# A change to a kernel

A Trainium2 kernel in raw Bass. Each change is traced through the code before it is run; then its result is given, and at the end why.

## The inputs

From the reference program:

~~~python
D_MODEL = 1024
BATCH = 1
SEQ = 512
DEPTH = 1
GRID_W = 64
CTX_LEN = 256
N_MIXERS = 4
D_FF = 4 * D_MODEL
N_MOD = 6
EPS = 1e-6
CONV_W = 3
HG_HEAD_DIM = 128
HG_HEADS = D_MODEL // HG_HEAD_DIM
HG_CHUNK = 32
S5_GROUP = 16
S5_GROUPS = D_MODEL // S5_GROUP
S5_STATE = 64
S5_DT_MIN = 1e-3
S5_DT_MAX = 1e-1
NA_HEADS = 16
NA_HEAD_DIM = D_MODEL // NA_HEADS
NA_ROWS = 8
NA_COLS = 16
NA_STRIP = 2 * NA_COLS
DEPTH_2 = 2
N_ATTN_HEADS = 8
HEAD_DIM = D_MODEL // 16
ATTN_DIM = N_ATTN_HEADS * HEAD_DIM
Q_BLOCK = 128
FORGET_BIAS_MEAN = 3.0
POOL_WINDOWS = (2, 4, 8, 16)
N_POOL_GROUPS = len(POOL_WINDOWS)
POOL_GROUP_DIM = D_MODEL // 8
POOL_DIM = N_POOL_GROUPS * POOL_GROUP_DIM
EVEN_IN_DIM = 3 * ATTN_DIM + N_ATTN_HEADS + POOL_DIM
EVEN_MIX_DIM = ATTN_DIM + POOL_DIM
CONV_DIM = D_MODEL
CONV_WIDTH = 31
D_FF_2 = 2816
FFN_CONV_WIDTH = 3
N_EVEN = (DEPTH_2 + 1) // 2
N_ODD = DEPTH_2 // 2
_drawn_inputs = setup_inputs
def setup_inputs(seed=0):
    out = dict(first_inputs(seed))
    for name, value in second_inputs(seed + 1).items():
        if name != "x":
            out[name + "_2"] = value
    return out
def setup_inputs(seed=0):
    import zlib
    import numpy as np
    out = dict(_drawn_inputs(seed))
    spreads = {}
    factors = {'norm_gains': 3.136,
     'even_q_norm_g_2': 6.268,
     'even_k_norm_g_2': 4.957,
     'odd_dw_b_2': 3.386,
     'odd_ln_b_2': 6.951,
     'ffn_conv_b_2': 3.341,
     'odd_norm_g_2': 3.405,
     'odd_ln_g_2': 3.218}
    for name, (base, spread) in spreads.items():
        noise = np.random.default_rng([zlib.crc32(name.encode()), seed]).standard_normal(out[name].shape)
        drawn = base * np.exp(spread * noise) if base else spread * noise
        out[name] = jnp.asarray(drawn.astype(out[name].dtype))
    for name, factor in factors.items():
        out[name] = (out[name] * factor).astype(out[name].dtype)
    return out
~~~

## The kernel

This version passes the check below. Parts that the changes do not touch are left out, as marked.

~~~python
from contextlib import ExitStack
import concourse.bass as bass
from concourse import mybir
F32 = mybir.dt.float32
F32R = mybir.dt.float32r
ALU = mybir.AluOpType
ACT = mybir.ActivationFunctionType
AX = mybir.AxisListType
ds = bass.ds
P = 128
T = 512
TB = T // P
D = 1024
DC = D // P
F1 = 4 * D
F2 = 2816
NG = F2 // P
HEADS, DH = 8, 64
WINDOWS = (2, 4, 8, 16)
WINDOW_STEPS = sum(w.bit_length() - 1 + w - 1 for w in WINDOWS)
TAPS = 31
PADU = TAPS - 1
TAPS_PE = (0, 3, 4, 4, 4, 5, 9, 13)
TAPS_ADD = (10, 10, 10, 10, 10, 10, 9, 7)
TAPS_EARLY = 10
TAPS_DVE = tuple(TAPS - a - b for a, b in zip(TAPS_PE, TAPS_ADD))
RING = 6
POOL_SUMS = 4
EPS = 1e-6
UW = 256
MASKED = 1e30
LN_EXP, SILU, SIGMOID = "natural_log_exp_and_others", "silu_and_others", "sigmoid_and_others"
U_SCIN, U_SCOUT, U_MLP = 0, 12, 16
U_EVEN = U_MLP + 32
U_EOUT = U_EVEN + 8
U_PW1 = U_EOUT + 4 + 34
U_PW2 = U_PW1 + 8
U_FFN = (U_EOUT + 4, U_PW2 + 4)
U_END = U_FFN[1] + 34
GROUPS = ((0, 4, 8), (4, 4, 8), (8, 3, 6))
ROWS, TILE_ROWS = {}, []
# ... lines 42 to 52 left out
VT = len(TILE_ROWS)
TILE_COL = [sum(TILE_ROWS[:t]) for t in range(VT)]
S_EPS, S_BF, S_CS, S_MOD, S_DUMP = 0, 1, 2, 10, 58
S_MN, S_RS, S_RR = 112, 120, 128
S_GS0, S_MG0, S_GS1, S_MG1, S_Q8, S_RT = 66, 74, 82, 90, 98, 100
ST_X0, ST_Y0, ST_X1, ST_Y1, ST_X2, ST_F0, ST_X3, ST_F1 = range(8)
def summed(a):
    return (a // 2 + 1, (a + 1) // 2) if a < 8 else (a - 3, 4)
def window_mods(u):
    first = 8 + u + (u + 2) // 3
    return range(first, first + (2 if u % 3 == 0 else 1))
def scaled_tap(n, k):
    return sum(TAPS_ADD[:n]) + k
def added_tap(n, k):
    return scaled_tap(n, k) - n - 1
SUMMED_BY_PE = (ST_X1, ST_X2)
def summed_before(stat):
    return stat - sum(other < stat for other in SUMMED_BY_PE)
ROOT_LATE = (ST_X2, ST_F0, ST_F1)
def program(nc, i, out):
    ctx = ExitStack()
    with ctx:
        base = (nc.sbuf_base + 63) // 64 * 64
        def at(name, kib, shape, dt=F32):
            return nc.alloc_sbuf_tensor_at(name, shape, dt, offset=base + int(kib * 1024))
        def sem(name):
            return ctx.enter_context(nc.semaphore(name))
        X = at("X", 0, [P, DC, T])
        XH = at("XH", 16, [P, DC, T], F32R)
        XL = at("XL", 32, [P, DC, T], F32R)
        OT = at("OT", 16, [P, TB, T])
        PS = at("PS", 24, [P, 4, T])
        HH = at("HH", 48, [P, 8, T], F32R)
        HL = at("HL", 64, [P, 8, T], F32R)
        VROW = at("VROW", 48, [P, VT, P])
        CR = at("CR", 48, [97, HEADS, T])
        UP = at("UP", 64, [P, 4, 16 + T])
        PA = at("PA", 72.5, [P, 2, 16 + T])
        RAW = at("RAW", 80, [P, 2, 8, UW])
        WH = at("WH", 96, [P, 2, 8, UW], F32R)
        WL = at("WL", 112, [P, 2, 8, UW], F32R)
        Y = at("Y", 128, [P, DC, T])
        XROW = at("XROW", 128, [P, TB, D])
        QK = at("QK", 128, [P, 8, T])
        UPAD = at("UPAD", 128, [P, DC, PADU + T])
        VCOL = at("VCOL", 145, [P, sum(TILE_ROWS)])
        MACC = at("MACC", 148.5, [P, 6 * D])
        SQT = at("SQT", 148.5, [P, 8, T])
        V = at("V", 164.5, [P, TB, T])
        CV = at("CV", 148.5, [P, DC, T])
        ARAW = at("ARAW", 172.5, [P, 2, 8, UW])
        FRAW = at("FRAW", 172.5, [P, 8, P])
        FH = at("FH", 176.5, [P, 8, P], F32R)
        FL = at("FL", 180.5, [P, 8, P], F32R)
        DG = at("DG", 172.5, [P, 2, max(TAPS_PE), P])
        PIVOT = at("PIVOT", 186.5, [P, T])
        CP = at("CP", 48, [P, 8, T])
        PRD = at("PRD", 64, [P, RING, T])
        SQS = at("SQS", 76, [P, T])
        WP = at("WP", 184.5, [P, 4, P])
        QS = at("QS", 172.5, [97, 2, T])
        KS = at("KS", 176.5, [97, 2, T])
        PR = at("PR", 180.5, [P, 2, T])
        PT = at("PT", 188.5, [P, 2, T])
        TA = at("TA", 188.5, [P, 2, T])
        TF = at("TF", 192.5, [P, 2, T])
        CA = at("CA", 188.5, [8, 2, 256 + T])
        ZP = at("ZP", 196.5, [P, 2, 2 + T])
        R = at("R", 200.75, [P, T])
        SQ = at("SQ", 202.75, [P, T])
        IDENT = at("IDENT", 204.75, [P, P])
        ONES = at("ONES", 205.25, [P, P])
        BD = at("BD", 205.75, [P, P])
        MASK = at("MASK", 206.25, [P, P])
        small = at("small", 206.75, [P, 136])
        PS_ = ctx.enter_context(nc.psum_tensor("PSUM", [P, 8, T], F32))
        ST_BANK, COL_BANK = 4, 5
        S_BANKS = (2, 3, 6, 7)
        TURN_BANKS, LAST_BANKS = (6, 7, 4, 5), (2, 3, 6, 7)
        TAP_BANKS, SUM_BANK, SQUARE_BANK = ((4, 5), (6, 7)), 4, 5
        def col(name, k=0, n=1):
            t, r = ROWS[name]
            return VCOL[:, ds(k + (TILE_COL[t] + r), n)] if not isinstance(k, int) else \
                VCOL[:, TILE_COL[t] + r + k:TILE_COL[t] + r + k + n]
        def sc_(k, n=1):
            return small[:, k:k + n]
# ... lines 139 to 145 left out
        s_const, s_const0 = sem("constants_ready"), sem("constants_cleared")
        s_xt, s_xe, s_vt, s_ve = sem("x_turned"), sem("x_copied"), sem("vectors_turned"), sem("vectors_copied")
# ... lines 148 to 169 left out
        a_ot, a_h = sem("attn_out_turned"), sem("attn_out_hi")
        g_s, g_u, g_v, g_o, g_d, g_m = (sem("conf_" + x) for x in
                                        ("sigmoid", "input", "tap", "scaled_sum_added", "diagonals", "taps_pe"))
        g_p, g_a, g_x, g_z, g_n, g_c, g_k = (sem("conf_" + x) for x in
                                             ("scaled_taps", "scaled_taps_added", "chunk", "first_chunks_centred",
                                              "first_mean", "first_mean_copied", "minus_mean_weights"))
# ... lines 176 to 183 left out
        def wview(name, layer=0):
            return i[name][layer].rearrange("(k p) n -> p k n", p=P)
        @block.sync
        def _(sp):
            def load(u, j, w, c0, k0=0, kn=8):
                if not (isinstance(u, int) and u < 2):
                    sp.wait_ge(s_lo, u * 2 - 2)
                sp.dma_start(RAW[:, j, 0:kn, :], w[:, k0:k0 + kn, ds(c0, UW)]).then_inc(s_raw[j], 16)
            def load_mod(a):
                if a in (3, 5, 7, 9):
                    sp.wait_ge(s_ap, summed(a - 2)[1])
                elif a >= 2:
                    sp.wait_ge(s_ad, summed(a - 2)[0])
                sp.dma_start(ARAW[:, a % 2], ada[:, :, a * UW:a * UW + UW]).then_inc(s_ar[a % 2], 16)
            ada = wview("ada_w")
            x_rows = i["x"][0].rearrange("(b p) d -> p b d", p=P)
            def rows(name, ap, n):
                t, r = ROWS[name]
                sp.dma_start(VROW[r:r + n, t, :], ap).then_inc(s_vin if t else s_vin0, 16)
            def r128(ap):
                return ap.rearrange("(r p) -> r p", p=P)
# ... lines 205 to 209 left out
            load_mod(1)
            sp.dma_start(XROW[:, :, :], x_rows).then_inc(s_xin, 16)
            rows("even_norm", r128(i["even_norm_g_2"][0]), 8)
            rows("odd_norm", r128(i["odd_norm_g_2"][0]), 8)
# ... lines 214 to 273 left out
            def feed_forward(layer):
                up, down = wview("ffn_w_up_2", layer), wview("ffn_w_down_2", layer)
                u = U_FFN[layer]
                for first, steps, kn in GROUPS:
                    with sp.Fori(0, steps) as it:
                        load(it * 2 + u, 0, up, it * UW + first * UW)
                        load(it * 2 + (u + 1), 1, up, it * UW + (F2 + first * UW))
                    u += 2 * steps
                    with sp.Fori(0, 2) as it:
                        for j in range(2):
                            load(it * 2 + (u + j), j, down, it * (2 * UW) + j * UW, 2 * first, kn)
                    u += 4
# ... lines 286 to 297 left out
            for n in range(3):
                sp.wait_ge(s_yc, 2 * n + 4)
                sp.dma_start(rows_out[:, :, n * UW:n * UW + UW], XROW[:, :, n * UW:n * UW + UW]).then_inc(s_out, 16)
            for b in range(TB):
                sp.wait_ge(s_ya, b + 1)
                sp.dma_start(out[0, b * P:b * P + P, 3 * UW:D], XROW[:, b, 3 * UW:D]).then_inc(s_out, 16)
            sp.wait_ge(s_out, 16 * (3 + TB))
        @block.gpsimd
        def _(pool):
            for m, v in ((IDENT, 0.0), (ONES, 1.0), (BD, 0.0), (MASK, 0.0)):
                pool.memset(m[:, :], v).then_inc(s_const0, 1)
            pool.memset(sc_(S_EPS), EPS).then_inc(s_const, 1)
            pool.wait_ge(s_const0, 4)
            pool.affine_select(out=IDENT[:, :], in_=IDENT[:, :], compare_op=ALU.not_equal, fill=1.0, base=0,
                               pattern=[[-1, P]], channel_multiplier=1).then_inc(s_const, 1)
            pool.affine_select(out=MASK[:, :], in_=MASK[:, :], compare_op=ALU.is_ge, fill=MASKED, base=0,
                               pattern=[[-1, P]], channel_multiplier=1).then_inc(s_const, 1)
            for h in range(2):
                pool.wait_ge(s_const, 3 + h)
                pool.memset(BD[h * DH:h * DH + DH, h * DH:h * DH + DH], 1.0).then_inc(s_const, 1)
            pool.wait_ge(s_const, 5)
            pool.memset(ZP[:, :, 0:1], 0.0).then_inc(s_const, 1)
            pool.wait_ge(s_const, 6)
            pool.memset(ZP[:, :, T + 1:T + 2], 0.0).then_inc(s_const, 1)
            pool.wait_ge(s_mm, U_MLP + 32)
# ... lines 323 to 334 left out
                    pool.tensor_tensor(dst, src[:, lo:], src[:, lo - have:16 + T - have], ALU.add).then_inc(e_w, 1)
                    src, have, step = PA[:, step % 2, :], 2 * have, step + 1
            for g, w in enumerate(WINDOWS):
                for t in range(w - 1):
                    pool.wait_ge(e_w, step)
                    pool.tensor_scalar(PS[:, g, t:t + 1], PS[:, g, t:t + 1], float(w) / (t + 1), 0.0,
                                       ALU.mult, ALU.add).then_inc(e_w, 1)
                    step += 1
            pool.wait_ge(a_s, 8 * (HEADS // 2))
            pool.memset(MASK[:, :], -1.0 / P).then_inc(g_k, 1)
            def add_scaled(n):
                for k in range(1, TAPS_ADD[n]):
                    before = added_tap(n, k)
                    pool.wait_ge(g_p, scaled_tap(n, k) + 1)
                    if before:
                        pool.wait_ge(g_a, before)
                    pool.tensor_tensor(CP[:, n, :], CP[:, n, :], PRD[:, before % RING, :], ALU.add).then_inc(g_a, 1)
            def add_sums(n):
                pool.wait_ge(g_x, n + 1)
                pool.wait_ge(n_p, n - 1)
                pool.tensor_tensor(SQ[:, :], SQ[:, :], CV[:, n, :], ALU.add).then_inc(n_p, 1)
                pool.wait_ge(n_q, n + 1)
                pool.wait_ge(n_b, n - 1)
                pool.tensor_tensor(SQS[:, :], SQS[:, :], TA[:, n % 2, :], ALU.add).then_inc(n_b, 1)
# ... lines 359 to 361 left out
            pool.wait_ge(g_c, 1)
            pool.tensor_tensor(CP[:, 0, :], CV[:, 0, :], PIVOT[:, :], ALU.add).then_inc(g_z, 1)
            pool.tensor_tensor(CV[:, 1, :], CV[:, 1, :], PIVOT[:, :], ALU.add).then_inc(g_z, 1)
            add_scaled(4)
            pool.wait_ge(g_z, 2)
            pool.tensor_tensor(SQ[:, :], CP[:, 0, :], CV[:, 1, :], ALU.add).then_inc(n_p, 1)
            pool.wait_ge(n_q, 2)
            pool.tensor_tensor(SQS[:, :], TA[:, 0, :], TA[:, 1, :], ALU.add).then_inc(n_b, 1)
# ... lines 370 to 376 left out
        def _(act):
            def hi_half(u, j, half, kn=8):
                if half == 0:
                    if not (isinstance(u, int) and u < 2):
                        act.wait_ge(s_mm, u - 1)
                    act.wait_ge(s_raw[j], (u - j) * 8 + 16)
                    if isinstance(u, int) and U_PW1 <= u < U_PW2:
                        act.wait_ge(s_gate[j], (u - U_PW1 - j) * 8 + 16)
                a, b = (0, 4) if half == 0 else (4, kn)
                act.activation(WH[:, j, a:b, :], RAW[:, j, a:b, :], ACT.Copy).then_inc(s_hi, 1)
            def prep_late(u):
                hi_half(u, 1, 0)
                hi_half(u, 1, 1)
            def square(stat, m, src):
                q = 8 * stat + m
                act.wait_ge(s_xu, q + 1)
                if m_at_least(m, 2):
                    if stat in SUMMED_BY_PE:
                        act.wait_ge(s_sqp, 7 * SUMMED_BY_PE.index(stat) + m - 1)
                    else:
                        act.wait_ge(s_sqa, m + (9 * summed_before(stat)))
                act.activation(TF[:, m % 2 if isinstance(m, int) else 0, :], src, ACT.Square).then_inc(s_sqr, 1)
            def m_at_least(m, n):
                return not isinstance(m, int) or m >= n
            def rms(stat, scale):
                act.wait_ge(s_ss, stat + 1)
                act.activation(R[:, :], PS_[:, ST_BANK, :], ACT.Ln, bias=sc_(S_EPS), scale=scale).then_inc(s_ln, 1)
                act.wait_ge(s_ln, stat + 1)
                act.activation(R[:, :], R[:, :], ACT.Exp, scale=-0.5).then_inc(s_r, 1)
            def split_shift(m, gs, sh):
                for c in range(DC):
                    act.wait_ge(sp_t, 8 * m + c + 1)
                    act.activation(TF[:, c % 2, :], TA[:, c % 2, :], ACT.Identity, scale=sc_(gs + c),
                                   bias=sc_(sh + c)).then_inc(sp_y, 1)
                    act.wait_ge(sp_y, 8 * m + c + 1)
                    act.activation(XH[:, c, :], TF[:, c % 2, :], ACT.Copy).then_inc(sp_h, 1)
            def split(m, gain, k):
                for c in range(DC):
                    act.wait_ge(sp_t, 8 * m + c + 1)
                    act.activation(XH[:, c, :], TA[:, c % 2, :], ACT.Copy, scale=col(gain, k + c)).then_inc(sp_h, 1)
            def split_unscaled(stat, c, gain, k):
                act.wait_ge(s_xu, 8 * stat + c + 1)
                act.activation(XH[:, c, :], X[:, c, :], ACT.Copy, scale=col(gain, k + c)).then_inc(sp_g, 1)
            act.wait_ge(s_ve, 1)
            act.activation(sc_(S_CS, 8), col("c", 0, 8), ACT.Silu).then_inc(s_cs, 1)
# ... lines 422 to 518 left out
            def decay_rows(n):
                act.wait_ge(e_cr, 32)
                act.wait_ge(a_qk, 2 * n + 2)
                act.activation(QS[64:65, n % 2, :], CR[64:65, n, :], ACT.Copy).then_inc(a_row, 1)
                act.activation(KS[96:97, n % 2, :], CR[96:97, n, :], ACT.Copy).then_inc(a_row, 1)
            decay_rows(0)
            decay_rows(1)
            for s in range(4 * HEADS + 2):
# ... lines 527 to 533 left out
                if s >= 2:
                    k, n = s - 2, ((s - 2) % 4 + 1) * P
                    act.wait_ge(a_t, k + 1)
                    if k >= 2:
                        act.wait_ge(a_o, k - 1)
                    act.activation(PT[:, k % 2, 0:n], PS_[:, 4 + k % 2, 0:n], ACT.Copy).then_inc(a_tc, 1)
                if s % 4 == 1 and 5 <= s < 4 * HEADS - 4:
                    decay_rows(s // 4 + 1)
            for c in range(4):
                act.wait_ge(a_ot, 16)
                act.activation(HH[:, c, :], PS_[:, c, :], ACT.Copy).then_inc(a_h, 1)
            for g in range(4):
                act.wait_ge(s_pm, g + 1)
                act.activation(HH[:, 4 + g, :], PS_[:, 4 + g, :], ACT.Copy, scale=col("pool_scale", g)).then_inc(e_ph, 1)
            def out_window(stat, u, n, gain, k):
                for c in range(2):
                    split_unscaled(stat, n + c, gain, k)
                    square(stat, n + c, X[:, n + c, :])
                hi_half(u + 2, u % 2, 0)
                hi_half(u + 2, u % 2, 1)
# ... lines 554 to 556 left out
            def turned_copy(nth, n):
                b = nth % 2 * 2
                act.wait_ge(s_yt, nth + 1)
                act.activation(XROW[:, b:b + 2, n * UW:n * UW + UW],
                               PS_[:, TURN_BANKS[nth % 4], :].rearrange("p (b n) -> p b n", b=2), ACT.Copy
                               ).then_inc(s_yc, 1)
            def feed_forward(layer, next_stat):
# ... lines 564 to 566 left out
                for first, steps, kn in GROUPS:
                    with act.Fori(0, steps) as it:
                        for j, half in ((0, 0), (1, NG)):
                            hi_half(it * 2 + (u + 2 + j), j, 0)
                            for c in range(2):
# ... lines 572 to 575 left out
                                act.activation(TA[:, c, :], ZP[:, c, 2:T + 2], ACT.Identity,
                                               scale=col(f"fw{layer}2", it * 2 + (half + 2 * first + c)),
                                               bias=col(f"fb{layer}", it * 2 + (half + 2 * first + c))).then_inc(f_t, 1)
                            hi_half(it * 2 + (u + 2 + j), j, 1)
                            for c in range(2):
# ... lines 581 to 583 left out
                                else:
                                    act.wait_ge(f_p, it * 2 + (t0 // 2 + 2 * first + c + 1))
                                    act.activation(HH[:, ds(it * 2 + c, 1), :], TF[:, c:c + 1, :], ACT.Copy).then_inc(f_h, 1)
                    u += 2 * steps
                    last = first + steps == 11
# ... lines 589 to 612 left out
            def square_chunk(n):
                if n < 2:
                    act.wait_ge(g_z, n + 1)
                else:
                    act.wait_ge(g_x, n + 1)
                    if n <= POOL_SUMS + 2:
                        act.wait_ge(n_b, max(1, n - 2))
                    else:
                        act.wait_ge(n_s, n - POOL_SUMS - 2)
                act.activation(TA[:, n % 2, :], CV[:, n, :] if n else CP[:, 0, :], ACT.Square).then_inc(n_q, 1)
            act.preload_act_table_set(SIGMOID)
            for n in range(DC):
                j = n % 2
                act.wait_ge(s_mm, U_PW1 + n + 1)
                if n >= 2:
                    act.wait_ge(g_u, n - 1)
                act.activation(TF[:, j, :], PS_[:, 2 * j + 1, :], ACT.Sigmoid).then_inc(g_s, 1)
                hi_half(U_PW1 + n + 2, j, 0)
                hi_half(U_PW1 + n + 2, j, 1)
                if n >= 3:
                    act.wait_ge(g_m, n - 2)
                for k in range(TAPS_PE[n]):
                    act.activation(DG[:, j, k, :], IDENT[:, :], ACT.Copy,
                                   scale=col("dw_w0", 8 * (TAPS - TAPS_PE[n] + k) + n)).then_inc(g_d, 1)
                if n == 2:
                    act.wait_ge(g_n, 1)
                    act.activation(PIVOT[:, :], PS_[:, TAP_BANKS[0][0], :], ACT.Copy).then_inc(g_c, 1)
                if n == DC - 1:
                    square_chunk(5)
                act.wait_ge(g_u, n + 1)
                for k in range(TAPS_ADD[n]):
                    if n == DC - 1 and k == 5:
# ... lines 645 to 667 left out
            for c in range(DC):
# ... lines 669 to 673 left out
                act.wait_ge(n_a, c + 1)
                act.activation(HH[:, c, :], TF[:, c % 2, :], ACT.Copy).then_inc(n_h, 1)
            act.preload_act_table_set(LN_EXP)
            for u in range(U_PW2, U_PW2 + 4):
# ... lines 678 to 684 left out
        def _(dve):
            tt, stt = dve.tensor_tensor, dve.scalar_tensor_tensor
            def lo_half(u, j, half, kn=8):
                dve.wait_ge(s_hi, u * 2 + (half + 1))
                a, b = (0, 4) if half == 0 else (4, kn)
                tt(WL[:, j, a:b, :], RAW[:, j, a:b, :], WH[:, j, a:b, :].bitcast(F32), ALU.subtract).then_inc(s_lo, 1)
            def prep_late(u):
                lo_half(u, 1, 0)
                lo_half(u, 1, 1)
            def clear_sum(stat):
                dve.memset(SQ[:, :], 0.0).then_inc(s_sqa, 1)
            def add_square(stat, m):
                dve.wait_ge(s_sqr, 8 * stat + m + 1)
                dve.wait_ge(s_sqa, 9 * summed_before(stat) + 1 + m)
                tt(SQ[:, :], SQ[:, :], TF[:, m % 2, :], ALU.add).then_inc(s_sqa, 1)
            def banks(j, c):
                return PS_[:, 2 * j + c, :]
            def mod_unit(a):
                dve.wait_ge(s_ar[a % 2], 16 * (a // 2 + 1))
                dst = MACC[:, a * UW:a * UW + UW]
                for k in range(8):
                    w, s = ARAW[:, a % 2, k, :], sc_(S_CS + k)
                    if k == 0:
                        dve.tensor_scalar(dst, w, s, None, ALU.mult).then_inc(s_as, 1)
                        continue
                    dve.wait_ge(s_as, 7 * (summed(a)[0] - 1) + k)
                    stt(dst, w, s, dst, ALU.mult, ALU.add).then_inc(s_as if k < 7 else s_ad, 1)
            def split(m, gs=None, gain=None, k=0):
                dve.wait_ge(s_r, (ST_X0, ST_X1, ST_X3)[m] + 1)
                def scaled(c):
                    tt(TA[:, c % 2, :], X[:, c, :], R[:, :], ALU.mult).then_inc(sp_t, 1)
# ... lines 716 to 728 left out
            def lo_unscaled(stat, c, gain, k):
                dve.wait_ge(sp_g, 8 * ROOT_LATE.index(stat) + c + 1)
                stt(XL[:, c, :], X[:, c, :], col(gain, k + c), XH[:, c, :].bitcast(F32), ALU.mult, ALU.subtract
                    ).then_inc(s_x, 1)
            def post_norm(stat, nth, gate, gain=None):
                dve.wait_ge(s_r, stat + 1)
                def scaled(c):
                    tt(TA[:, c % 2, :], Y[:, c, :], R[:, :], ALU.mult).then_inc(s_pn, 1)
# ... lines 737 to 926 left out
            def scaled_head(n):
                lo, hi, pair = n % 2 * DH, n % 2 * DH + DH, n // 2
                if n >= 2:
                    dve.wait_ge(a_s, 4 * n - 4)
                stt(QS[0:DH, n % 2, :], QK[lo:hi, pair, :], small[lo:hi, S_Q8:S_Q8 + 1], SQT[lo:hi, pair, :],
                    ALU.mult, ALU.mult).then_inc(a_qk, 1)
                stt(KS[0:DH, n % 2, :], QK[lo:hi, pair + 4, :], col("k_g")[lo:hi, :], SQT[lo:hi, pair + 4, :],
                    ALU.mult, ALU.mult).then_inc(a_qk, 1)
# ... lines 935 to 1020 left out
            def pw1_window(n):
                j = n % 2
                dve.wait_ge(s_mm, U_PW1 + n + 1)
                dve.wait_ge(g_s, n + 1)
                tt(UPAD[:, n, PADU:], PS_[:, 2 * j, :], TF[:, j, :], ALU.mult).then_inc(g_u, 1)
                dve.wait_ge(g_u, n + 1)
                dve.tensor_copy(sc_(S_DUMP), sc_(S_EPS)).then_inc(s_ev, 1)
                lo_half(U_PW1 + n + 2, j, 0)
                lo_half(U_PW1 + n + 2, j, 1)
            def taps(n):
                done, single = sum(TAPS_DVE[:n]), n == DC - 1
                a, b = (PS_[:, bank, :] for bank in TAP_BANKS[n % 2])
                for tap in range(TAPS_DVE[n]):
                    if tap == TAPS_EARLY and n + 1 < DC:
                        pw1_window(n + 1)
                    src, w = UPAD[:, n, tap:tap + T], col("dw_w0", 8 * tap + n)
                    if tap == 0:
                        dve.tensor_scalar(b, src, w, col("dw_b", n), ALU.mult, ALU.add).then_inc(g_v, 1)
                        continue
                    if tap == 1 and n == 0:
                        dve.tensor_scalar(a, src, w, None, ALU.mult).then_inc(g_v, 1)
                        continue
                    if tap == 1 and not single:
                        dve.wait_ge(g_m, n)
                    if single:
                        dve.wait_ge(g_v, done + tap)
                    elif tap >= 2:
                        dve.wait_ge(g_v, done + (tap - 1))
                    acc = a if tap % 2 and not single else b
                    stt(acc, src, w, acc, ALU.mult, ALU.add).then_inc(g_v, 1)
                dve.wait_ge(g_v, done + TAPS_DVE[n])
                dve.wait_ge(g_a, added_tap(n, TAPS_ADD[n]))
                tt(CP[:, n, :], b, CP[:, n, :], ALU.add).then_inc(g_o, 1)
                dve.wait_ge(g_o, n + 1)
                if single:
                    dve.wait_ge(g_m, n)
                tt(CV[:, n, :], a, CP[:, n, :], ALU.add).then_inc(g_x, 1)
            dve.wait_ge(s_zero, 5)
            pw1_window(0)
# ... lines 1060 to 1064 left out
            def chunk(c):
                return CV[:, c, :] if c else CP[:, 0, :]
            def centred(c):
                stt(chunk(c), PS_[:, SUM_BANK, :], -1.0 / D, chunk(c), ALU.mult, ALU.add).then_inc(n_c, 1)
            def normed(c):
                dve.wait_ge(n_c, c + 1)
                tt(chunk(c), chunk(c), R[:, :], ALU.mult).then_inc(n_t, 1)
# ... lines 1072 to 1089 left out
            for b in range(TB):
                dve.wait_ge(s_yr, b + 1)
                tt(XROW[:, b, 3 * UW:D], PS_[:, LAST_BANKS[b], 0:UW], XROW[:, b, 3 * UW:D], ALU.add).then_inc(s_ya, 1)
        @block.tensor
        def _(pe):
            def product(u, j, mh, ml, kn=8, ready=None, base_=0, stat=None):
                if not (isinstance(u, int) and u < 2):
                    pe.wait_ge(s_ev, u - 1)
                for k in range(kn):
                    if k == 0 or k == 4:
                        pe.wait_ge(s_lo, u * 2 + (k // 4 + 1))
                    pe.wait_ge(ready, base_ + k + 1)
                    if stat is not None and k == 5:
                        channel_sum(stat)
                    for c in range(2):
                        wh, wl = (w[:, j, k, c * P:c * P + P] for w in (WH, WL))
                        o = PS_[:, 2 * j + c, :]
                        pe.matmul(o, wh, mh[:, k, :], start=(k == 0), stop=False)
                        pe.matmul(o, wh, ml[:, k, :], start=False, stop=False)
                        mm = pe.matmul(o, wl, mh[:, k, :], start=False, stop=(k == kn - 1))
                mm.then_inc(s_mm, 1)
            def x_units(u0, n, base_):
                with pe.Fori(0, n // 2) as it:
                    for j in range(2):
                        product(it * 2 + (u0 + j), j, XH, XL, 8, s_x, base_)
            def h_units(u0, n, base_, kn=8):
                with pe.Fori(0, n // 2) as it:
                    for j in range(2):
                        product(it * 2 + (u0 + j), j, HH, HL, kn, s_h, base_)
            def keep_busy(n, bank=7):
                for _ in range(n):
                    pe.matmul(PS_[:, bank, :], IDENT[:, :], VCOL[:, 0:T], start=True, stop=True)
            def channel_sum(stat):
                pe.wait_ge(s_sqa, 9 * summed_before(stat) + 9)
                if stat:
                    pe.wait_ge(s_r, stat)
                pe.matmul(PS_[:, ST_BANK, :], ONES[:, :], SQ[:, :], start=True, stop=True).then_inc(s_ss, 1)
            def square_to_sum(stat, m):
                pe.wait_ge(s_sqr, 8 * stat + m + 1)
                pe.matmul(PS_[:, ST_BANK, :], ONES[:, :], TF[:, m % 2, :], start=(m == 0), stop=(m == DC - 1)
                          ).then_inc(s_sqp if m < DC - 1 else s_ss, 1)
            def channel_sum_of_squares(stat):
                pe.wait_ge(s_r, stat)
                for m in range(DC):
                    square_to_sum(stat, m)
            def mod_product(a):
                pe.wait_ge(s_ar[a % 2], 16 * (a // 2 + 1))
                pe.wait_ge(s_cs, 1)
                for n in range(2):
                    for k in range(8):
                        mm = pe.matmul(PS_[:, COL_BANK, 2 * a + n:2 * a + n + 1], ARAW[:, a % 2, k, n * P:n * P + P],
                                       sc_(S_CS + k), start=(k == 0), stop=(k == 7))
                mm.then_inc(s_ap, 1)
            pe.wait_ge(s_const, 7)
            pe.wait_ge(s_vin0, 16 * 4)
            for t in range(VT):
                n = TILE_ROWS[t]
                if t == 1:
                    pe.wait_ge(s_vin, 16 * (7 + 4 + 2 + 8))
                if t >= 2:
                    pe.wait_ge(s_ve, t - 1)
                pe.transpose(PS_[:, 6 + t % 2, 0:n], VROW[0:n, t, :], IDENT[0:n, 0:n]).then_inc(s_vt, 1)
                if t == 0:
                    pe.wait_ge(s_xin, 16)
                    for c in range(DC):
                        if c >= 4:
                            pe.wait_ge(s_xe, c - 3)
                        for b in range(TB):
                            tr = pe.transpose(PS_[:, c % 4, b * P:b * P + P], XROW[:, b, c * P:c * P + P], IDENT[:, :])
                        tr.then_inc(s_xt, 1)
                    mod_product(1)
                    channel_sum(ST_X0)
            for a in (3, 5, 7):
                mod_product(a)
            pe.wait_ge(s_ad, 4)
            for n in (0, 1, 4, 5, 8, 9, 12, 13):
                mm = pe.matmul(PS_[:, COL_BANK, n:n + 1], MACC[:, n * P:n * P + P], ONES[:, 0:1], start=True, stop=True)
            mm.then_inc(s_ac, 1)
            pe.wait_ge(s_xe, 8)
            pe.wait_ge(s_ve, VT)
# ... lines 1170 to 1172 left out
            for u in range(12, 16):
                if u == 14:
                    pe.wait_ge(s_ad, 20)
                    pe.wait_ge(s_sm, 1)
                    for n in range(16, 48):
                        mm = pe.matmul(PS_[:, COL_BANK, n:n + 1], MACC[:, n * P:n * P + P], ONES[:, 0:1], start=True,
                                       stop=True)
                    mm.then_inc(s_ac, 1)
                product(u, u % 2, HH, HL, 8, s_h, 0)
            keep_busy(2)
# ... lines 1183 to 1196 left out
            for k in range(8):
# ... lines 1198 to 1204 left out
                if k == 7:
                    mm.then_inc(s_f, 1)
                for c in range(2):
                    wh, wl = (w[:, 0, k, c * P:c * P + P] for w in (WH, WL))
# ... lines 1209 to 1212 left out
                if k == 7:
                    mm.then_inc(s_mm, 1)
                square_to_sum(ST_X2, k)
            product(U_EVEN + 1, 1, XH, XL, 8, s_x, 16)
            pe.wait_ge(s_r, ST_X2 + 1)
            for b in range(TB):
                mm = pe.matmul(PS_[:, ST_BANK, b:b + 1], R[0:1, b * P:b * P + P], ONES[0:1, 0:1], start=True, stop=True)
            mm.then_inc(s_rt, 1)
            for j in range(2):
                product(U_EVEN + 2 + j, j, XH, XL, 8, s_x, 16)
            def head_sums(n0):
                for n in (n0, n0 + 1):
                    pe.wait_ge(e_sq, n + 1)
                    if n >= 2:
                        pe.wait_ge(e_ln, n - 1)
                    pe.matmul(PS_[:, 6 + n % 2, :], BD[:, :], SQT[:, n, :], start=True, stop=True).then_inc(s_hn, 1)
            for j in range(2):
                u = U_EVEN + 4 + j
                pe.wait_ge(s_ev, u - 1)
                pe.wait_ge(s_lo, 2 * u + 2)
                for b in range(TB):
                    o = PS_[:, 2 * j + b // 2, b % 2 * UW:b % 2 * UW + UW]
                    for k in range(8):
# ... lines 1236 to 1238 left out
                        mm = pe.matmul(o, xh, WL[:, j, k, :], start=False, stop=(k == 7))
                mm.then_inc(s_mm, 1)
                head_sums(2 * j)
            for j in range(2):
# ... lines 1243 to 1250 left out
            for s in range(4 * HEADS + 3):
                if s < 4 * HEADS:
                    h, qb, n = s // 4, s % 4, (s % 4 + 1) * P
                    pe.wait_ge(a_qk, 2 * h + 2)
                    pe.wait_ge(a_row, 2 * h + 2)
                    if s >= 4:
                        pe.wait_ge(a_e, s - 3)
                    bank = PS_[:, S_BANKS[s % 4], :]
                    pe.matmul(bank[:, 0:n], QS[:, h % 2, qb * P:qb * P + P], KS[:, h % 2, 0:n], start=True, stop=True)
                    pe.matmul(bank[:, n - P:n], IDENT[:, :], MASK[:, :], start=False, stop=True,
                              skip_group_check=True).then_inc(a_s, 1)
                if 2 <= s < 4 * HEADS + 2:
                    k = s - 2
                    pe.wait_ge(a_e, k + 1)
                    if k >= 2:
                        pe.wait_ge(a_tc, k - 1)
                    for b in range(k % 4 + 1):
                        tr = pe.transpose(PS_[:, 4 + k % 2, b * P:b * P + P], PR[:, k % 2, b * P:b * P + P], IDENT[:, :])
                    tr.then_inc(a_t, 1)
                if s >= 3:
                    k = s - 3
                    pe.wait_ge(a_tc, k + 1)
                    if k >= 2:
                        pe.wait_ge(a_oe, k - 1)
                    for b in range(k % 4 + 1):
                        mm = pe.matmul(PS_[:, k % 2, 0:DH], PT[:, k % 2, b * P:b * P + P],
                                       V[:, b, k // 4 * DH:k // 4 * DH + DH], start=(b == 0), stop=(b == k % 4))
                    mm.then_inc(a_o, 1)
            pe.wait_ge(a_oe, 32)
            for c in range(4):
                for b in range(TB):
                    pe.transpose(PS_[:, c, b * P:b * P + P], OT[:, b, c * P:c * P + P], IDENT[:, :]).then_inc(a_ot, 1)
            pe.wait_ge(s_wp, 16)
            for g in range(4):
                pe.wait_ge(e_mx, g + 1)
                pe.matmul(PS_[:, 4 + g, :], WP[:, g, :], UP[:, g, 16:], start=True, stop=True).then_inc(s_pm, 1)
            pe.wait_ge(s_x, 26)
            for u in range(U_EOUT, U_EOUT + 4):
                product(u, u % 2, HH, HL, 8, s_x, 24)
            def feed_forward(layer):
                u, h = U_FFN[layer], 40 + 22 * layer
# ... lines 1292 to 1301 left out
                    else:
                        last_columns(u, h + 2 * first, kn)
                    u += 4
            def turned(nth, n):
                for half in range(2):
                    bank = TURN_BANKS[(nth + half) % 4]
                    for b in range(2):
                        for c in range(2):
                            tr = pe.transpose(PS_[:, bank, b * UW + c * P:b * UW + c * P + P],
                                              X[:, 2 * n + c, (2 * half + b) * P:(2 * half + b) * P + P], IDENT[:, :])
                    tr.then_inc(s_yt, 1)
            def last_columns(u, base_, kn):
                pe.wait_ge(s_ev, u - 6)
                turned(0, 3)
                product(u, u % 2, HH, HL, kn, s_h, base_)
                product(u + 1, (u + 1) % 2, HH, HL, kn, s_h, base_)
                pe.wait_ge(s_ev, u + 1)
                turned(2, 0)
                product(u + 2, u % 2, HH, HL, kn, s_h, base_)
                pe.wait_ge(s_ev, u + 2)
                pe.wait_ge(s_yc, 2)
                turned(4, 1)
                j = (u + 3) % 2
                pe.wait_ge(s_lo, (u + 3) * 2 + 2)
                for b in range(TB):
                    if b == 2:
                        pe.wait_ge(s_ev, u + 3)
                        pe.wait_ge(s_yc, 4)
                        turned(6, 2)
                    if b >= 2:
                        pe.wait_ge(s_yc, b + 3)
                    o = PS_[:, LAST_BANKS[b], 0:UW]
                    for k in range(kn):
                        xh, xl = (x[:, k, b * P:b * P + P] for x in (HH, HL))
                        pe.matmul(o, xh, WH[:, j, k, :], start=(k == 0), stop=False)
                        pe.matmul(o, xl, WH[:, j, k, :], start=False, stop=False)
                        mm = pe.matmul(o, xh, WL[:, j, k, :], start=False, stop=(k == kn - 1))
                    mm.then_inc(s_yr, 1)
            feed_forward(0)
            keep_busy(2)
            channel_sum(ST_X3)
            keep_busy(3)
            def taps(n):
                first = sum(TAPS_PE[:n])
                o = PS_[:, TAP_BANKS[n % 2][0], :]
                pe.wait_ge(g_u, n + 1)
                if n >= 2:
                    pe.wait_ge(g_x, n - 1)
                    pe.wait_ge(g_c, 1)
                for k in range(TAPS_PE[n]):
                    pe.wait_ge(g_d, first + (k + 1))
                    tap = TAPS - TAPS_PE[n] + k
                    mm = pe.matmul(o, DG[:, n % 2, k, :], UPAD[:, n, tap:tap + T], start=(k == 0),
                                   stop=(n == 1 and k == TAPS_PE[n] - 1))
                if n >= 2:
                    mm = pe.matmul(o, MASK[:, :], CV[:, 0, :], start=False, stop=True)
                mm.then_inc(g_m, 1)
            def unit_with_taps(n):
                u, j = U_PW1 + n, n % 2
                pe.wait_ge(s_ev, u - 1)
                for k in range(8):
                    if k == 0 or k == 4:
                        pe.wait_ge(s_lo, u * 2 + (k // 4 + 1))
                    if k == 4 and n >= 2:
                        taps(n - 1)
                    pe.wait_ge(s_x, 40 + k + 1)
                    for c in range(2):
                        wh, wl = (w[:, j, k, c * P:c * P + P] for w in (WH, WL))
                        o = PS_[:, 2 * j + c, :]
                        pe.matmul(o, wh, XH[:, k, :], start=(k == 0), stop=False)
                        pe.matmul(o, wh, XL[:, k, :], start=False, stop=False)
                        mm = pe.matmul(o, wl, XH[:, k, :], start=False, stop=(k == 7))
                mm.then_inc(s_mm, 1)
            pe.wait_ge(g_k, 1)
            for n in range(DC):
                unit_with_taps(n)
                if n == 2:
                    pe.wait_ge(g_x, 1)
                    pe.matmul(PS_[:, TAP_BANKS[0][0], :], MASK[:, :], CV[:, 0, :], start=True, stop=True
                              ).then_inc(g_n, 1)
            taps(DC - 1)
            pe.wait_ge(g_x, DC - 1)
            pe.wait_ge(n_p, POOL_SUMS)
            pe.matmul(PS_[:, SUM_BANK, :], ONES[:, :], SQ[:, :], start=True, stop=False)
            pe.wait_ge(n_b, POOL_SUMS)
            pe.matmul(PS_[:, SQUARE_BANK, :], ONES[:, :], SQS[:, :], start=True, stop=False)
            for n in range(POOL_SUMS + 1, DC):
                pe.wait_ge(g_x, n + 1)
                mm = pe.matmul(PS_[:, SUM_BANK, :], ONES[:, :], CV[:, n, :], start=False, stop=(n == DC - 1))
                if n == DC - 1:
                    mm.then_inc(n_1, 1)
                pe.wait_ge(n_q, n + 1)
                pe.matmul(PS_[:, SQUARE_BANK, :], ONES[:, :], TA[:, n % 2, :], start=False, stop=(n == DC - 1)
                          ).then_inc(n_s, 1)
            def two_units(u, base_):
# ... lines 1397 to 1399 left out
                for first, last, units in ((0, 5, (0, 1)), (5, 8, (0,)), (5, 8, (1,))):
# ... lines 1401 to 1409 left out
                    if last == 8:
                        mm.then_inc(s_mm, 1)
            keep_busy(4, TAP_BANKS[1][1])
            two_units(U_PW2, 48)
# ... lines 1414 to 1416 left out
_INS = ["x", "c", "ada_w", "ada_b", "norm_gains", "mlp_w_in", "mlp_w_out", "sc_w_in", "sc_conv", "sc_w_out",
# ... lines 1418 to 1421 left out
def kernel(**inputs):
# ... lines 1423 to 1427 left out
    for name in _INS:
        a = _np.ascontiguousarray(inputs[name])
        arrays[f"in_{name}"] = a
        args[name] = nc.dram_tensor(f"in_{name}", a.shape, mybir.dt.from_np(a.dtype), kind="ExternalInput").ap()
    out = nc.dram_tensor("out", (1, T, D), F32, kind="ExternalOutput").ap()
# ... lines 1433 to 1436 left out
~~~

## The check

Each version is built for the chip and then run in the instruction-level simulator with its race detector on. The run must end, and the outputs must be finite and agree with the reference within bounds. A version can fail by a data race, a semaphore race, a deadlock, NaN or inf, wrong values, a read of memory that it has not written, or a refusal by the build. The simulator fills memory that was never written with NaN and refuses most reads of bytes that still belong to an earlier tile.

## Change 1, to the kernel above

~~~diff
--- before.py
+++ after.py
@@ -121,9 +121,11 @@
         R = at("R", 200.75, [P, T])
         SQ = at("SQ", 202.75, [P, T])
         IDENT = at("IDENT", 204.75, [P, P])
+        IDENT_R = at("IDENT_R", 204.75, [P, P], F32R)
         ONES = at("ONES", 205.25, [P, P])
         BD = at("BD", 205.75, [P, P])
         MASK = at("MASK", 206.25, [P, P])
+        MASK_R = at("MASK_R", 206.25, [P, P], F32R)
         small = at("small", 206.75, [P, 136])
         PS_ = ctx.enter_context(nc.psum_tensor("PSUM", [P, 8, T], F32))
         ST_BANK, COL_BANK = 4, 5
@@ -304,13 +306,13 @@
             sp.wait_ge(s_out, 16 * (3 + TB))
         @block.gpsimd
         def _(pool):
-            for m, v in ((IDENT, 0.0), (ONES, 1.0), (BD, 0.0), (MASK, 0.0)):
+            for m, v in ((IDENT_R, 0.0), (ONES, 1.0), (BD, 0.0), (MASK_R, 0.0)):
                 pool.memset(m[:, :], v).then_inc(s_const0, 1)
             pool.memset(sc_(S_EPS), EPS).then_inc(s_const, 1)
             pool.wait_ge(s_const0, 4)
-            pool.affine_select(out=IDENT[:, :], in_=IDENT[:, :], compare_op=ALU.not_equal, fill=1.0, base=0,
+            pool.affine_select(out=IDENT_R[:, :], in_=IDENT[:, :], compare_op=ALU.not_equal, fill=1.0, base=0,
                                pattern=[[-1, P]], channel_multiplier=1).then_inc(s_const, 1)
-            pool.affine_select(out=MASK[:, :], in_=MASK[:, :], compare_op=ALU.is_ge, fill=MASKED, base=0,
+            pool.affine_select(out=MASK_R[:, :], in_=MASK[:, :], compare_op=ALU.is_ge, fill=MASKED, base=0,
                                pattern=[[-1, P]], channel_multiplier=1).then_inc(s_const, 1)
             for h in range(2):
                 pool.wait_ge(s_const, 3 + h)
@@ -1257,7 +1259,7 @@
                         pe.wait_ge(a_e, s - 3)
                     bank = PS_[:, S_BANKS[s % 4], :]
                     pe.matmul(bank[:, 0:n], QS[:, h % 2, qb * P:qb * P + P], KS[:, h % 2, 0:n], start=True, stop=True)
-                    pe.matmul(bank[:, n - P:n], IDENT[:, :], MASK[:, :], start=False, stop=True,
+                    pe.matmul(bank[:, n - P:n], IDENT_R[:, :], MASK_R[:, :], start=False, stop=True,
                               skip_group_check=True).then_inc(a_s, 1)
                 if 2 <= s < 4 * HEADS + 2:
                     k = s - 2
~~~

### Trace

1. Hunks, in order.
   - Hunk 1 adds `IDENT_R` at 204.75 KiB and `MASK_R` at 206.25 KiB. Both are `[P, P]` in F32R, over the bytes of `IDENT` and `MASK`.
   - Hunk 2 writes the two memsets (signalling `s_const0`) and the two `affine_select` outputs (signalling `s_const`) under the F32R names. Their inputs stay F32.
   - Hunk 3 has the causal mask matmul read `IDENT_R` and `MASK_R`, adding into banks 2, 3, 6 and 7. `a_s` is still incremented there.

2. Addresses. A `[128, 128]` four-byte tensor takes 512 B per partition. `IDENT_R` covers 204.75 to 205.25, exactly `IDENT`, and ends where `ONES` begins. `MASK_R` covers 206.25 to 206.75 and ends where `small` begins. Both starts are four-byte aligned, and no space is added.

3. Writers before the first read. The Pool engine issues four memsets and then `pool.wait_ge(s_const0, 4)`, so all four have completed before `affine_select` reads `IDENT[:, :]`. The bytes were written as F32R zero, whose bit pattern is plain zero. Each selection maps an element onto its own address, since input and output have the same width. The Trainium skill warns that the Q7 cores are not ordered between instructions, but the completion wait covers this.

4. Do the semaphore counts still hold? `s_const` gets 1 from the EPS memset, 2 from the selections, 2 from BD and 2 from ZP, which is 7. The waits `3 + h`, 5 and 6 are unchanged, and the tensor queue opens with `pe.wait_ge(s_const, 7)`. The aliased names therefore reach the PE only after every write has completed.

5. Loop over s, first trip. At s=0, n=128. The F32 product of `QS` and `KS` writes `bank[:, 0:128]` of bank 2 with start=True. The F32R product then adds to columns 0:128 with start=False. At s=3, n=512, so the product fills bank 7 and the mask adds to 384:512. At s=17, n=256, the bank is 3 and the mask adds to 128:256. At s=31, n=512, it is bank 7 again. Each mask range lies inside the range just written, so its bits are set and the add accumulates.

6. Does changing operand type inside one accumulation group matter? The output AP is F32 in both instructions. Accumulation goes by has_written bits, and the Trainium skill's PSUM page states matmuls complete in issue order, so the mask add lands after the product. `a_s` rises on the second instruction, and the reader waits on that count. `skip_group_check=True` is kept.

7. Values. Under F32R an element may lose low mantissa bits. The identity holds 0 and 1, both exact. The mask holds 0 and 1e30, and a rounded 1e30 remains about 1e30. Each output gets one nonzero product at most, so unmasked scores receive exactly 0 and keep their F32 value. Masked entries stay huge and finite, so the exponential sees the same extremes as before. Neither inf nor a wrong score arises.

8. Other readers of these bytes. The transposes and `keep_busy` read `IDENT` as F32, where 1.0 and 0.0 are unchanged. The `DG` activations scale `IDENT[:, :]`, again exact. `pool.memset(MASK[:, :], -1.0 / P)` waits for `a_s` at 8 * 4 = 32, and 4 * HEADS = 32 mask products signal it. The last F32R read is thus complete. Later taps and mean products read `MASK` as F32, and -1/128 is exact. `pe.wait_ge(g_k, 1)` precedes them.

9. Are the operands legal? Both sides of the changed matmul are F32R, so the types match, with 128 rows and 128 columns. Moving data is in SBUF and output in PSUM. The kernel already runs F32R products from `WH` and `XH` that were written under F32R names, and the new pair is likewise written under its F32R names by `affine_select`. Activations writing F32R are printed. A Pool memset and a Pool selection writing F32R are new forms, and the Trainium skill does not say whether they are accepted. Their element size is four bytes and the engine touches only SBUF. A builder refusal of those forms remains possible, with no printed rule for it.

10. Weighing. Ordering, counts, bounds and values are closed. The riskiest new access is the PE's read of `IDENT_R` and `MASK_R`, closed by `pe.wait_ge(s_const, 7)` for the first read and by the wait on `a_s` at 32 before the overwrite. The remaining doubt is build acceptance of Pool writes in F32R. The forecast is that the check should pass.

Verdict before the run: it passes the check (chance of passing: 70 in 100).

### Result

The version was refused by the build.

~~~text
AssertionError: memset: ap has dtype dt.float32r, which MEMSET cannot write (the compiler back end fails NEFF generation with NCC_IXCG864, an ISA check); memset a float32 bitcast of the access pattern instead, ap.bitcast(dt.float32), which fills it with the constant's float32 bits (a float32r matmul truncates the low 12 mantissa bits of whatever the tile holds)
  line 1435, in kernel: program(nc, args, out)
  line 307, in program: @block.gpsimd
  line 310, in _: pool.memset(m[:, :], v).then_inc(s_const0, 1)
~~~

## Trying a fix

Step 9 left a Pool memset in F32R as a possible refusal. The message confirms it: MEMSET cannot write float32r. The loop at line 307 gives line 310 `IDENT_R` first and would give it `MASK_R` too. Both zero fills must go through the float32 views.

~~~diff
--- before.py
+++ after.py
@@ -307,5 +307,5 @@
         @block.gpsimd
         def _(pool):
-            for m, v in ((IDENT_R, 0.0), (ONES, 1.0), (BD, 0.0), (MASK_R, 0.0)):
+            for m, v in ((IDENT, 0.0), (ONES, 1.0), (BD, 0.0), (MASK, 0.0)):
                 pool.memset(m[:, :], v).then_inc(s_const0, 1)
             pool.memset(sc_(S_EPS), EPS).then_inc(s_const, 1)
~~~

`IDENT` and `MASK` are float32 tensors over the same bytes, so both memsets become legal and every count and address stays. The selections still write all of `IDENT_R` and `MASK_R`, and the mask matmul still reads those names. The remaining risk is that the build also refuses float32r as the output of a Pool `affine_select`, which the memset refusal hid. The message restricts MEMSET alone, so passing is the likelier outcome. Chance of passing: 77 in 100.

The patched version read memory that it had not written, or went out of bounds.

~~~text
RuntimeError: Attempt to read data for sbuf tensor IDENT_92 (id: 49) accessed memory that's potentially conflicting with
  - IDENT_R_93 (line 77, 
~~~

### A second try, on top of the first

The run shows the first fault is gone: the memsets and selections built, and another fault that the refusal hid now shows. The message, cut after "(line 77,", says that a read for `IDENT_92` touches memory potentially conflicting with `IDENT_R_93`. Change 1 allocates two tensors at 204.75. The memset writes through `IDENT`, then `affine_select` writes the same 512 bytes per partition through `IDENT_R`, so those bytes belong to `IDENT_R`. The transposes, `keep_busy` and the `DG` activations still read `IDENT`, which no later write reclaims. `MASK_R` at 206.25 has the same slip: the mask matmul works, but ownership is split between two tensors. A repair can give one tensor two dtype views. Redefining both names as bitcasts does so at the declarations, and every use keeps its F32R type.

~~~diff
--- before.py
+++ after.py
@@ -122,9 +122,9 @@
         SQ = at("SQ", 202.75, [P, T])
         IDENT = at("IDENT", 204.75, [P, P])
-        IDENT_R = at("IDENT_R", 204.75, [P, P], F32R)
+        IDENT_R = IDENT[:, :].bitcast(F32R)
         ONES = at("ONES", 205.25, [P, P])
         BD = at("BD", 205.75, [P, P])
         MASK = at("MASK", 206.25, [P, P])
-        MASK_R = at("MASK_R", 206.25, [P, P], F32R)
+        MASK_R = MASK[:, :].bitcast(F32R)
         small = at("small", 206.75, [P, 136])
         PS_ = ctx.enter_context(nc.psum_tensor("PSUM", [P, 8, T], F32))
~~~

Both views now belong to the tensors `IDENT` and `MASK`, so float32 reads after the selections find bytes of their own tensor. The selections still write, and the mask matmul still reads, float32r. `IDENT_R[:, :]` slices an access pattern, as `bank[:, 0:n]` already does. Printed bitcasts go only from F32R to F32; the opposite direction as an output is the new risk, as is a later fault in the mixed-type accumulation. Counts and addresses are unchanged. Chance of passing: 84 in 100.

The patched version passed the check.

The run confirms both patches together. The program passes the check and was not run on a chip. The first patch removes the two refused memsets. The second only quiets the simulator's ownership check: the bytes, element types and order of every access stay as the first patch left them. The float32r mask product is kept. The bitcasts could instead stand at each use. The `MASK_R` line is not proven alone.

Line 307 is "@block.gpsimd", and the loop is line 309. "MASK_R ... has the same slip" is wrong for the printed reads: `MASK` is refilled through its own name before the PE reads it again.

## Why change 1 failed

The rule that decides the first refusal comes from the build message: MEMSET may not write a float32r access pattern, whatever its value or address. Before the change, the default F32 declarations kept this loop's memsets within the rule.

The second rule is the simulator's. For most reads, bytes last written through one allocated tensor may not be read through another tensor laid over them. The cut message names the two tensors and not the read. That the read comes after the selection follows from the printed order, since the memset before the selection now writes through `IDENT` itself. A bitcast of one tensor makes no second owner. Before the change, `IDENT` was written and read under a single name.

On a chip. The build refuses this version, so no program exists and nothing reaches a chip.

The trace in hindsight. Step 9 went wrong. It reached the right place, calling "A Pool memset and a Pool selection writing F32R" new forms, and then let the forecast pass because there was "no printed rule for it". It also treated the two forms as one doubt. The runs separate them: the memset is refused, and the selection is accepted in the patched version.

Step 9 drew support from F32R products and from activations that write F32R. Neither shows what MEMSET may write. In the printed original, every memset goes to a tensor declared with the default F32: `IDENT`, `ONES`, `BD`, `MASK`, `ZP`, `small` and `SQ`. That does not prove the rule, but it leaves the new form without a precedent and deserved more weight.

Step 3 argued that F32R zero has the bit pattern of plain zero, which settles the value and not the legality. Step 7 spoke of a rounded 1e30, whereas the message says that the low 12 mantissa bits are truncated. The value stays close either way.

Steps 2 and 8 missed the second fault. They checked that the aliases cover the same bytes and that `IDENT` still holds 1.0 and 0.0, but not which tensor had written those bytes last. Step 3 missed it too: in the change as first written, the selections read `IDENT` and `MASK` right after memsets under `IDENT_R` and `MASK_R`, and the first patch removed that case. Step 10 named the PE's read of `IDENT_R` and `MASK_R` as the riskiest new access. The memset before it and the reads of `IDENT` after the selection were the riskier ones. The counts in steps 4, 5 and 8 recount correctly.

To carry over. When a change retypes a tensor or adds a float32r alias, check each instruction that writes it, memset separately from activation or `affine_select`. By the build message, memset cannot write float32r. Give it a float32 access pattern of the same bytes, for which the message suggests a bitcast. Make the alias a bitcast of one tensor, not a second tensor at the same address, when reads under the old name follow a write under the new one.
